# A change to a kernel

A Trainium2 kernel in raw Bass. Each change is traced through the code before it is run; then its result is given, and at the end why.

## The inputs

From the reference program:

~~~python
D_MODEL = 2048
BATCH = 1
SEQ = 256
DEPTH = 1
HEAD_DIM = 128
MOBA_HEADS = 8
MOBA_WIDTH = MOBA_HEADS * HEAD_DIM
MOBA_BLOCK = 256
MOBA_TOPK = 3
MOBA_Q_CHUNK = 16
DN_HEADS = 8
DN_WIDTH = DN_HEADS * HEAD_DIM
DN_CONV = 4
DN_CHUNK = 64
NORM_EPS = 1e-6
IN_SPLITS = (MOBA_WIDTH, MOBA_WIDTH, MOBA_WIDTH, MOBA_WIDTH,
             3 * DN_WIDTH, DN_WIDTH,
             DN_HEADS, DN_HEADS,
             D_MODEL, D_MODEL)
IN_WIDTH = sum(IN_SPLITS)
kernel_name = "moba_gated_deltanet_hybrid"
_drawn_inputs = setup_inputs
def setup_inputs(seed: int = 0) -> dict:
    key = jax.random.key(seed)
    ks = jax.random.split(key, 12)
    f32 = jnp.float32
    nrm = lambda k, shape, scale: jax.random.normal(k, shape, f32) * scale
    x = jax.random.normal(ks[0], (BATCH, SEQ, D_MODEL), f32)
    norm_gain = 1.0 + nrm(ks[1], (DEPTH, D_MODEL), 0.02)
    w_in = nrm(ks[2], (DEPTH, D_MODEL, IN_WIDTH), D_MODEL ** -0.5)
    conv_w = nrm(ks[3], (DEPTH, DN_CONV, 3 * DN_WIDTH), DN_CONV ** -0.5)
    a_log = jnp.log(jax.random.uniform(ks[4], (DEPTH, DN_HEADS), f32, 1.0, 16.0))
    dt = jnp.exp(jax.random.uniform(ks[5], (DEPTH, DN_HEADS), f32, math.log(1e-3), math.log(1e-1)))
    dt_bias = dt + jnp.log(-jnp.expm1(-dt))
    dn_norm_gain = 1.0 + nrm(ks[6], (DEPTH, HEAD_DIM), 0.02)
    w_branch_a = nrm(ks[7], (DEPTH, MOBA_WIDTH, D_MODEL), MOBA_WIDTH ** -0.5)
    w_branch_b = nrm(ks[8], (DEPTH, DN_WIDTH, D_MODEL), DN_WIDTH ** -0.5)
    w_out = nrm(ks[9], (DEPTH, D_MODEL, D_MODEL), D_MODEL ** -0.5)
    final_norm_gain = 1.0 + nrm(ks[10], (D_MODEL,), 0.02)
    return {"x": x, "norm_gain": norm_gain, "w_in": w_in, "conv_w": conv_w,
            "a_log": a_log, "dt_bias": dt_bias, "dn_norm_gain": dn_norm_gain,
            "w_branch_a": w_branch_a, "w_branch_b": w_branch_b, "w_out": w_out,
            "final_norm_gain": final_norm_gain}
def setup_inputs(seed=0):
    import zlib
    import numpy as np
    out = dict(_drawn_inputs(seed))
    spreads = {}
    factors = {'norm_gain': 4.98, 'dn_norm_gain': 8.0, 'final_norm_gain': 2.866}
    for name, (base, spread) in spreads.items():
        noise = np.random.default_rng([zlib.crc32(name.encode()), seed]).standard_normal(out[name].shape)
        drawn = base * np.exp(spread * noise) if base else spread * noise
        out[name] = __import__('jax').numpy.asarray(drawn.astype(out[name].dtype))
    for name, factor in factors.items():
        out[name] = (out[name] * factor).astype(out[name].dtype)
    return out
~~~

## The kernel

This version passes the check below. Parts that the changes do not touch are left out, as marked.

~~~python
from contextlib import ExitStack
import concourse.bass as bass
from concourse import mybir
ALU = mybir.AluOpType
ACT = mybir.ActivationFunctionType
# ... lines 6 to 11 stand in the diff
KT = D // P
H = 8
W = H * P
CH = 512
# ... lines 16 to 20 left out
NC = D // CH
RING = 4
UK = 2
UNITS = 3 * KT // UK
SLOTS = 3 * KT
LEAD = 3
BU = H // UK
OU = KT // UK
FIRST_A = H * UNITS
FIRST_B = FIRST_A + NC * BU
FIRST_O = FIRST_B + NC * BU
LEVELS = 2
BS = 32
EPS = 1e-6
SCALE = float(P) ** -0.5
FAR = -1e30
C_CONV, C_CUM, C_BETA, C_REST, C_SLOPE, C_ALL = 0, 12, 14, 16, 17, 18
# ... lines 38 to 51 stand in the diff
    with ctx:
        def sb(name, shape, dt=F32):
            return ctx.enter_context(nc.sbuf_tensor(name, shape, dt))
        def sem(name):
            return ctx.enter_context(nc.semaphore(name))
# ... lines 57 to 59 left out
        xt_hi = sb("xt_hi", [P, KT, SEQ], F32R)
        xt_lo = sb("xt_lo", [P, KT, SEQ], F32R)
        ya_hi = sb("ya_hi", [P, H, SEQ], F32R)
        ya_lo = sb("ya_lo", [P, H, SEQ], F32R)
        yb_hi = sb("yb_hi", [P, H, SEQ], F32R)
        yb_lo = sb("yb_lo", [P, H, SEQ], F32R)
        wba_parts = yb_hi[:, 0:2, :].rearrange("p a n -> p (a n)").rearrange("p (k e n) -> p k e n", k=KT, e=2)
# ... lines 67 to 73 left out
        ident = sb("ident", [P, P])
# ... lines 75 to 94 left out
        sp = sb("sp", [P, 4, T, H])
# ... lines 96 to 100 left out
        conv = sb("conv", [P, 3, SEQ])
        convs = sb("convs", [P, 3 * SEQ])
        baT = convs[0:4 * H, 2 * SEQ:3 * SEQ]
# ... lines 104 to 134 left out
        yb = sb("yb", [P, T, P])
        mo_nat = sb("mo_nat", [P, T, CH])
        mo_z = sb("mo_z", [P, T, P])
        moT = sb("moT", [P, 2, SEQ])
        sm = sb("sm", [P, 3 * P])
        prob = sb("prob", [P, 3 * P])
# ... lines 141 to 146 stand in the diff
        dn_ps = ctx.enter_context(nc.psum_tensor("dn_ps", [P, 2 * CH], F32))
        mo_ps = ctx.enter_context(nc.psum_tensor("mo_ps", [P, 2 * CH], F32))
        A, B = dn_ps[:, 0:CH], dn_ps[:, CH:2 * CH]
        C, E = mo_ps[:, 0:CH], mo_ps[:, CH:2 * CH]
# ... lines 151 to 182 left out
        xs_set, sub_step, xc_ready = sem("xs_set"), sem("sub_step"), sem("xc_ready")
        xe_ready, xo_ready, xf_ready = sem("xe_ready"), sem("xo_ready"), sem("xf_ready")
        y_done, y_ready, xy_done = sem("y_done"), sem("y_ready"), sem("xy_done")
        y0_done, y0_ready, cross_done, r1_ready, y1_done, y1_ready, o_done = (sem(n) for n in (
# ... lines 187 to 200 stand in the diff
        gain_landed, sum_ready, f_squared = sem("gain_landed"), sem("sum_ready"), sem("f_squared")
        f_total, f_mean, fr_ready, f_gained = (sem(n) for n in (
            "f_total", "f_mean", "fr_ready", "f_gained"))
        last_gained, y_act, y_dve, stored, stored_act = (sem(n) for n in (
# ... lines 205 to 212 left out
        def x_bank(k):
            bank = pj[1][:, 0, :] if k == 1 else [A, B, C, E][k // 2 % 4]
            return bank[:, 0:SEQ] if k < 2 else bank[:, k % 2 * SEQ:(k % 2 + 1) * SEQ]
        def parts(number):
            spare = number - (FIRST_O + NC * OU - RING)
            if spare < 0:
                return w_hi[:, number % RING, :], w_lo[:, number % RING, :]
            cs = slice(spare % 2 * UK * CH, (spare % 2 + 1) * UK * CH)
            return tuple(m[:, :, :].rearrange("p h t -> p (h t)")[:, cs]
# ... lines 222 to 227 stand in the diff
                gate_col = OFF_GATE if first else sp.snap(h * CH + OFF_GATE)
                for j in range(UNITS):
                    slot = j % RING
                    if first and j < XU:
                        cs = slice(j * UK * P, (j + 1) * UK * P)
                        sp.dma_start(x_sb[:, :, cs], x[:, cs].rearrange("(t p) n -> p t n", p=P)
                                     ).then_inc(x_landed[j], 16)
                    used = None if first and j < RING else h * UNITS + j - RING + 1
# ... lines 236 to 241 stand in the diff
                        if j < UNITS // 3 * 2:
                            branch = 1 if j < UNITS // 3 else 0
                            dst = dst.rearrange("p (a n) -> p a n", a=4)
                            src = w_in[r, branch * 4 * W:(branch + 1) * 4 * W].rearrange(
                                "p (a w) -> p a w", a=4)[:, :, bass.ds(head_col, P)]
                        else:
# ... lines 248 to 253 stand in the diff
                        sp.dma_start(wba[:, :].rearrange("p (k n) -> p k n", k=KT),
                                     w_in[:, OFF_BETA:OFF_GATE].rearrange("(k p) n -> p k n", p=P)
                                     ).then_inc(wba_landed, 16)
                    if first and j == 6:
                        sp.dma_start(alog[:, :], a_log.rearrange("(a n) -> a n", a=1).to_broadcast([P, H])
                                     ).then_inc(small_landed, 16)
                        sp.dma_start(dtb[:, :], dt_bias.rearrange("(a n) -> a n", a=1).to_broadcast([P, H])
                                     ).then_inc(small_landed, 16)
                    if first and j == UNITS // 3 * 2:
                        sp.wait_ge(cum_turned, 1)
                        sp.dma_start(cum_rows.rearrange("t (h p) -> (t h) p", p=P), cumT[:, :]).then_inc(cum_stored, 16)
                    if not first and j == 2:
                        sp.wait_ge(cum_stored, 16)
                        sp.dma_start(cum_row[:, :, :], cum_rows[:, bass.ds(head_col, P)].rearrange("(a t) n -> a t n", a=1).to_broadcast([P, T, P])
                                     ).then_inc(cum_landed, 16)
                    if first and j == 8:
                        sp.dma_start(dn_gain[:, :], dn_norm_gain.rearrange("(a n) -> a n", a=1).to_broadcast([P, P])
                                     ).then_inc(gain_row_landed, 16)
            iteration(0, True)
            with sp.Fori(1, H) as h:
                iteration(h, False)
            def chunk(wmat, c, units, first_unit):
                col = c * CH if isinstance(c, int) else sp.snap(c * CH)
                for j in range(units):
                    slot = j % RING
                    sp.wait_ge(lo_ready, c * units + (first_unit + j - RING + 1))
                    for i in reversed(range(UK)):
# ... lines 281 to 287 stand in the diff
            for c in range(NC):
                chunk(w_out, c, OU, FIRST_O)
                if c == 0:
                    sp.wait_ge(merged, T * NC)
                    for j in range(NC):
                        sp.dma_start(gate[:, j, :, :], x[:, j * CH:(j + 1) * CH].rearrange("(t p) n -> p t n", p=P)
                                     ).then_inc(x_again[j], 16)
                    sp.wait_ge(mT_done, 2 * NC)
                    sp.dma_start(gate[:, NC:NC + NC // 2, :, :].rearrange("p c t n -> p (c t n)"),
# ... lines 297 to 299 left out
            for t, count, cs in ((0, 1, (0, n)), (0, 2, (n, D)), (1, 3, (CH, 2 * CH)), (1, 4, (2 * CH, n)), (1, 5, (n, D))):
                sp.wait_ge(y_dve, count)
                src = last[:, t:t + 1, :] if cs[0] == n else gate[:, cs[0] // CH:cs[1] // CH, t, :]
                sp.dma_start(out[t * P:(t + 1) * P, cs[0]:cs[1]].rearrange("p (c n) -> p c n", n=CH),
                             src).then_inc(stored, 16)
            sp.wait_ge(stored, 16 * 5)
            sp.wait_ge(stored_act, 16)
        @block.gpsimd
        def _(pool):
            pool.memset(ident[:, :], 0.0).then_inc(const_step, 1)
            pool.wait_ge(const_step, 1)
            pool.affine_select(out=ident[:, :], in_=ident[:, :], compare_op=ALU.not_equal, fill=1.0, base=0,
# ... lines 312 to 355 left out
            pool.tensor_tensor(blocks_half[:, :], ident[:, :], half[:, 2:3].to_broadcast([P, P]), ALU.mult).then_inc(const_step, 1)
            pool.tensor_tensor(diag[:, 0:64], ident[:, 0:64], ident[:, 64:128], ALU.add).then_inc(const_step, 1)
# ... lines 358 to 386 left out
            def head(h, first):
# ... lines 388 to 394 left out
                row = tabs[:, bass.ds(h, 1), :]
# ... lines 396 to 427 left out
            with pool.Fori(1, H) as h:
# ... lines 429 to 441 left out
        def _(pe):
            def keep_busy(n):
                for _ in range(n):
                    pe.transpose(pj[1][:, 1, 0:P], ident[:, :], ident[:, :])
# ... lines 446 to 448 left out
            pe.transpose(E[:, 0:KT], gains[:, :], ident[0:KT, 0:KT]).then_inc(cols_turned, 1)
            def turn_x(g):
# ... lines 451 to 455 left out
                for q in range(4):
                    k, t = 2 * g + q // 2, q % 2
                    mm = pe.transpose(x_bank(k)[:, t * P:(t + 1) * P], x_sb[:, t, k * P:(k + 1) * P], ident[:, :])
                mm.then_inc(x_turned, 1)
            def unit(slot, number, hi, lo, k0, bank, kt_all, free, between=None):
                pe.wait_ge(lo_ready, number + 1)
                for t in range(T):
                    if k0 == 0:
                        free(t)
                    for i in range(UK):
# ... lines 466 to 470 left out
                        mm = pe.matmul(bank[:, t, :], lo[:, k, tok], w_hi[:, slot, cs], start=False,
                                       stop=(k == kt_all - 1))
                    if t == T - 1:
                        mm.then_inc(unit_used, 1)
                    elif k == kt_all - 1:
                        mm.then_inc(tile0_done, 1)
                    if between is not None:
                        between(t)
            def first_unit():
# ... lines 480 to 482 left out
                for k in range(UK):
# ... lines 484 to 488 left out
                    for t in range(T):
# ... lines 490 to 493 left out
                        mm = pe.matmul(pj[0][:, t, :], xt_lo[:, k, tok], w_hi[:, 0, cs], start=False, stop=False)
                mm.then_inc(unit_used, 1)
                turn_x(2)
            def dn_step(s, h, first=False):
                if s == S_TURN:
                    pe.wait_ge(dn_nat_ready, T * h + T)
                    if not first:
                        pe.wait_ge(yb_ready, T * h)
                    for p in range(3):
                        for t in range(T):
                            mm = pe.transpose(dn_ps[:, (p * T + t) * P:(p * T + t + 1) * P],
                                              dn_nat[:, t, p * P:(p + 1) * P], ident[:, :])
                    mm.then_inc(dn_turned, 1)
                if first and s == S_DEC_FIRST:
                    pe.wait_ge(hs_ready, h + 1)
                    pe.wait_ge(cum_cols_ready, T)
                    pe.transpose(E[0:T * H, 2 * P:3 * P], cum_cols[:, :, :].rearrange("p t h -> p (t h)"), ident[:, :])
                    for t in range(T):
                        mm = pe.transpose(E[:, t * P:(t + 1) * P], hs[:, C_CUM + t:C_CUM + t + 1].to_broadcast([P, P]),
                                          ident[:, :])
                    mm.then_inc(dec_done, 1)
                if s == S_KK:
# ... lines 516 to 523 stand in the diff
                        pe.wait_ge(dsub_ready, 5)
                        pe.wait_ge(cum_turned, 1)
                    else:
                        pe.wait_ge(ya_ready, T * h)
                    for t in range(T):
                        mm = pe.transpose(E[:, t * P:(t + 1) * P], convs[:, t * P:(t + 1) * P], ident[:, :])
                    mm.then_inc(nat_done, 1)
                if s == S_XT:
                    pe.wait_ge(v_ready, (LEVELS + 1) * h + LEVELS)
                    pe.transpose(B[:, 0:P], v[:, :], ident[:, :]).then_inc(vT_done, 1)
# ... lines 534 to 543 left out
                if s == S_Y0:
                    pe.wait_ge(xf_ready, T * h + 1)
                    pe.matmul(A[:, 0:P], xf[:, 0, :], vb[:, 0, :], start=True, stop=True).then_inc(y0_done, 1)
                if s == S_R1:
# ... lines 548 to 550 left out
                if s == S_Y1:
                    pe.wait_ge(r1_ready, h + 1)
                    pe.wait_ge(xf_ready, T * h + T)
                    pe.matmul(A[:, P:2 * P], xf[:, 1, :], r1[:, :], start=True, stop=True).then_inc(y1_done, 1)
                if s == S_O:
# ... lines 556 to 567 stand in the diff
                    pe.wait_ge(vb_ready, T * h + T)
                    for p in range(2):
                        for t in range(T):
                            mm = pe.transpose(C[:, (p * T + t) * P:(p * T + t + 1) * P],
                                              mo_nat[:, t, p * P:(p + 1) * P], ident[:, :])
                    mm.then_inc(mo_turned, 1)
                if s == M_QK:
                    pe.wait_ge(moT_ready, h + 1)
                    pe.wait_ge(q_squared, T * h + T)
                    pe.matmul(E[:, 0:P], moT[:, 0, 0:P], moT[:, 1, 0:P], start=True, stop=True)
                    pe.matmul(E[:, P:3 * P], moT[:, 0, P:2 * P], moT[:, 1, :], start=True, stop=True).then_inc(qk_done, 1)
                if s == M_PT:
                    pe.wait_ge(prob_ready, T * h + T)
                    for i in range(3):
                        mm = pe.transpose(C[:, i * P:(i + 1) * P], prob[:, i * P:(i + 1) * P], ident[:, :])
                    mm.then_inc(pt_done, 1)
                if s == M_PV:
                    pe.wait_ge(pt_ready, h + 1)
                    v = [mo_nat[:, t, 2 * P:3 * P] for t in range(T)]
# ... lines 587 to 597 stand in the diff
                n = 2 * H
                for k in range(KT):
                    pe.matmul(E[0:2 * n, 0:SEQ], wba_parts[:, k, :, :].rearrange("p e n -> p (e n)"), xt_hi[:, k, :],
                              start=(k == 0), stop=False)
                    mm = pe.matmul(E[0:n, 0:SEQ], wba_parts[:, k, 0, :], xt_lo[:, k, :], start=False, stop=(k == KT - 1))
                mm.then_inc(ba_done, 1)
            def beta_decay_turned():
                pe.wait_ge(baT_ready, 1)
                n = 2 * H
                for t in range(T):
                    mm = pe.matmul(C[:, t * n:(t + 1) * n], baT[:, t * P:(t + 1) * P], fold[:, :], start=True, stop=True)
                mm.then_inc(ba_turned, 1)
            def cumulate():
# ... lines 611 to 614 left out
                pe.matmul(C[:, 64:64 + T * H], causal[:, :], g, start=True, stop=True)
                pe.matmul(C[:, 128:128 + T * H], ones[:, :], g, start=True, stop=True)
                pe.matmul(C[:, 192:192 + H], causal_flip[:, :], gl[:, 1, :], start=True, stop=True)
                pe.matmul(C[:, 256:256 + H], flip[:, :], beta[:, 1, :], start=True, stop=True).then_inc(cum_done, 1)
            def iteration(h, first):
                for j in range(1 if first else 0, UNITS):
# ... lines 621 to 634 left out
                    def between(t, j=j):
# ... lines 636 to 638 left out
                        if first and s == 5:
                            pe.wait_ge(taps_landed, 16)
                            pe.transpose(pj[1][:, 0, SEQ:SEQ + 96], rows[:, :], ident[0:96, 0:96]).then_inc(taps_turned, 1)
                        if not first:
                            dn_step(s + SLOTS, h - 1)
                        dn_step(s, h, first)
                        mo_step(s, h, first)
# ... lines 646 to 654 left out
            with pe.Fori(1, H) as h:
                iteration(h, False)
            def branch(c, hi, lo, first_unit, number, dn):
                for j in range(BU):
# ... lines 659 to 665 left out
                    def between(t, j=j):
                        dn_step(dn + T * j + t + SLOTS, H - 1)
                    if c == 0 and j == BU - 1:
                        pe.wait_ge(ya_lo_ready, H)
                    unit(j % RING, first_unit + c * BU + j, hi, lo, UK * j, pj[number % 2], H, free, between)
            for c in range(NC):
                branch(c, ya_hi, ya_lo, FIRST_A, c, 2 * BU * c)
            def turn_merged(c):
# ... lines 674 to 677 left out
                for half in range(2):
                    for q in range(4):
                        i, t = 2 * half + q // 2, q % 2
                        mm = pe.transpose(ps[:, (4 * half + q) * P:(4 * half + q + 1) * P],
                                          gate[:, NC + c, t, i * P:(i + 1) * P], ident[:, :])
                    mm.then_inc(mT_done, 1)
            for c in range(NC):
# ... lines 685 to 689 left out
                for j in range(BU):
                    if c == 0 and j == BU - 1:
                        pe.wait_ge(yb_lo_ready, H)
                    unit(j % RING, FIRST_B + c * BU + j, yb_hi, yb_lo, UK * j, pj[c % 2], H, free)
# ... lines 694 to 709 left out
            for t, units in ((0, range(RING)), (1, range(RING)), (0, range(RING, OU)), (1, range(RING, OU))):
                if units[0] == 0:
                    pe.wait_ge(sum_ready, T * (c - 2) + t + 1)
                tok = slice(t * P, (t + 1) * P)
                for unit_k in units:
# ... lines 715 to 718 left out
                    for i in range(UK):
# ... lines 720 to 723 left out
                        mm = pe.matmul(pj[c % 2][:, t, :], xt_lo[:, k, tok], hi[:, cs], start=False, stop=(k == KT - 1))
                    if t == T - 1:
                        mm.then_inc(unit_used, 1)
                    elif unit_k == OU - 1:
                        mm.then_inc(tile0_done, 1)
        @block.scalar
        def _(act):
            def split(slot, number, landed, first=False):
                act.wait_ge(w_landed[slot], landed - 16 if slot == 0 else landed)
                if not first:
                    act.wait_ge(unit_used, number - RING + 1)
                act.activation(w_hi[:, slot, :], w_raw[:, slot, :], ACT.Copy).then_inc(hi_ready, 1)
            act.wait_ge(ident_made, 1)
            act.activation(fr[:, 0, 0:1], ident[:, 0:1], ACT.Copy).then_inc(table_loaded, 1)
            act.wait_ge(cols_ready, 1)
            for g in range(XU):
                act.wait_ge(x_turned, g + 1)
                for k in (2 * g, 2 * g + 1):
                    act.activation(xt_hi[:, k, :], x_bank(k), ACT.Copy,
                                   scale=cols[:, 96 + k:97 + k]).then_inc(xt_hi_ready, 1)
                    if k == 0:
                        act.wait_ge(first_landed, 16)
                        act.activation(w_hi[:, 0, 0:CH], w_raw[:, 0, 0:CH], ACT.Copy).then_inc(first_hi, 1)
                    if k == 1:
                        act.wait_ge(w_landed[0], 16)
                        act.activation(w_hi[:, 0, CH:], w_raw[:, 0, CH:], ACT.Copy).then_inc(hi_ready, 1)
                if g > 0:
                    split(g % RING, g, (g // RING + 1) * 32, g < RING)
            def start_stats():
                act.wait_ge(wba_landed, 16)
                act.activation(wba_parts[:, :, 0, :], wba[:, :].rearrange("p (k n) -> p k n", k=KT),
                               ACT.Copy).then_inc(wba_hi_ready, 1)
                act.activation(gate[:, NC:NC + NC // 2, :, :].rearrange("p c t n -> p (c t n)"), x_sb[:, 0, :], ACT.Square,
                               accum_out=rx[:, 0:1]).then_inc(x_squared_act, 1)
            def tables():
                act.wait_ge(ba_done, 1)
                act.activation(baT[:, :], E[0:4 * H, 0:SEQ], ACT.Copy).then_inc(baT_ready, 1)
                act.wait_ge(rx_ready, 1)
                act.wait_ge(ba_turned, 1)
                for t in range(T):
                    act.activation(ba[:, t, :], C[:, t * 2 * H:(t + 1) * 2 * H], ACT.Copy,
# ... lines 765 to 767 left out
                act.wait_ge(tab_step, 2)
                act.activation(sp[:, 1, :, :], sp[:, 1, :, :], ACT.Exp).then_inc(tab_act, 1)
                act.wait_ge(small_landed, 32)
# ... lines 771 to 776 stand in the diff
                        act.wait_ge(rx_ready, 1)
                    if not first:
                        act.wait_ge(dn_turned, h)
                        act.wait_ge(dn_z_ready, h)
                        act.wait_ge(o_squared, T * h)
                    for t in range(T):
                        wait_chunk(act, t, 3 * h, UNITS * h + UNITS // 3 - 1)
                        act.activation(dn_nat[:, t, :], pj[0][:, t, :], ACT.Copy,
# ... lines 785 to 788 left out
                if s == S_SILU:
# ... lines 790 to 793 left out
                    act.activation(convs[:, 2 * P:].rearrange("p (a n) -> p a n", n=P)[:, 0:4:3, :],
                                   conv[:, 1:3, SEQ - 1:P - 1:-1], ACT.Silu).then_inc(convs_ready, 1)
                    act.activation(convs[:, 3 * P:5 * P].rearrange("p (a n) -> p a n", n=P),
                                   conv[:, 1:3, 0:P], ACT.Silu).then_inc(convs_ready, 1)
                    if not first:
                        act.wait_ge(yb_ready, T * h)
# ... lines 800 to 807 left out
                if s == S_KK + 2:
# ... lines 809 to 811 left out
                    for t in range(T):
                        act.activation(vb[:, t, :], C[:, t * P:(t + 1) * P], ACT.Copy,
                                       scale=kn[:, 3, t:t + 1]).then_inc(vb_ready, 1)
                if s in S_Y:
                    act.wait_ge(y_done, LEVELS * h + S_Y.index(s) + 1)
                    act.activation(ysb[:, :], A[:, 0:P], ACT.Copy).then_inc(y_ready, 1)
                if s == S_Y0:
# ... lines 819 to 821 left out
                    act.activation(y[:, 0, :], A[:, 0:P], ACT.Copy).then_inc(y0_ready, 1)
                if s == S_Y1:
                    act.wait_ge(y1_done, h + 1)
                    act.activation(y[:, 1, :], A[:, P:2 * P], ACT.Copy).then_inc(y1_ready, 1)
                if s == S_O:
                    act.wait_ge(o_done, h + 1)
                    if not first:
                        act.wait_ge(o_mean, h)
# ... lines 830 to 838 stand in the diff
                    if not first:
                        act.wait_ge(pv_done, h)
                        act.wait_ge(mo_z_ready, h)
                    for t in range(T):
                        wait_chunk(act, t, 3 * h + 1, UNITS * h + 2 * UNITS // 3 - 1)
                        act.activation(mo_nat[:, t, :], pj[1][:, t, :], ACT.Copy,
                                       scale=rx[:, 4 + t:5 + t]).then_inc(mo_nat_ready, 1)
                if s == M_TURN:
                    act.wait_ge(mo_turned, h + 1)
                    act.activation(moT[:, :, :].rearrange("p a t -> p (a t)"), C, ACT.Copy).then_inc(moT_ready, 1)
                    if not first:
                        act.wait_ge(ya_ready, T * h)
                    act.activation(mo_z[:, :, :], mo_nat[:, :, 3 * P:4 * P], ACT.Silu).then_inc(mo_z_ready, 1)
                if s == M_EXP:
                    act.wait_ge(mx_ready, h + 1)
                    if not first:
                        act.wait_ge(rsum_ready, h)
                    act.activation(prob[:, 0:P], sm[:, 0:P], ACT.Exp, bias=mx[:, 0:1], scale=SCALE,
                                   accum_out=mx[:, 2:3]).then_inc(prob_ready, 1)
                    act.activation(prob[:, P:3 * P], sm[:, P:3 * P], ACT.Exp, bias=mx[:, 1:2], scale=SCALE,
                                   accum_out=mx[:, 3:4]).then_inc(prob_ready, 1)
# ... lines 860 to 868 stand in the diff
                act.activation(gate[:, bass.ds(h, 1), t, :].rearrange("p a n -> p (a n)"), pj[0][:, t, :],
                               ACT.Copy, scale=rx[:, 4 + t:5 + t]).then_inc(gate_ready, 1)
            def iteration(h, first):
                for s in range(SLOTS):
                    if first and s == 2 * XU - 6:
                        start_stats()
                    if first and s == 2 * XU - 1:
# ... lines 876 to 881 stand in the diff
                        gates(h, 0)
                    if s == SLOTS - 1:
                        gates(h, 1)
                    n = s // 2 + LEAD
                    if s % 2 == (1 if s >= SLOTS - 2 else 0) and not (first and n < XU):
                        split(n % RING, h * UNITS + n, (h * (UNITS // RING) + n // RING + 1) * 32)
            iteration(0, True)
            with act.Fori(1, H) as h:
                iteration(h, False)
            def tail_split(n):
                if n < FIRST_O + NC * OU - RING:
                    split(n % RING, n, (n // RING + 1) * 32)
                else:
                    slot = n % RING
                    act.wait_ge(w_landed[slot], (n // RING + 1) * 32 - (16 if slot == 0 else 0))
                    act.activation(parts(n)[0], w_raw[:, slot, :], ACT.Copy).then_inc(hi_ready, 1)
# ... lines 898 to 905 stand in the diff
                            act.wait_ge(gate_ready, T * H)
                        act.activation(gate[:, n, :, :], gate[:, n, :, :], ACT.Sigmoid).then_inc(sig_ready, 1)
            def merged_hi(c):
                ps = [dn_ps, mo_ps][c % 2]
                for half in range(2):
                    act.wait_ge(mT_done, 2 * c + half + 1)
                    act.activation(xt_hi[:, 4 * c + 2 * half:4 * c + 2 * half + 2, :].rearrange("p k t -> p (k t)"),
                                   ps[:, half * CH:(half + 1) * CH], ACT.Copy).then_inc(mT_hi_ready, 1)
            for n in range(NC * BU):
                tail_split(FIRST_B + n + LEAD)
                if n % BU == 2 and n > BU:
                    merged_hi(n // BU - 1)
# ... lines 918 to 936 left out
            act.activation(sq[:, 1, 0:SEQ], gate[:, c, 1, 0:SEQ], ACT.Square,
# ... lines 938 to 940 left out
            act.activation(gate[:, 0, 1, :], gate[:, 0, 1, :], ACT.Copy, scale=fr[:, 2, 1:2]).then_inc(y_act, 1)
# ... lines 942 to 944 left out
        def _(dve):
# ... lines 946 to 952 left out
            for g in range(XU):
# ... lines 954 to 965 left out
                if g == 4:
                    dve.wait_ge(taps_turned, 1)
                    dve.tensor_copy(cols[:, 0:96], pj[1][:, 0, SEQ:SEQ + 96]).then_inc(cols_ready, 1)
            def start_stats():
# ... lines 970 to 977 left out
                dve.tensor_tensor(fold[:, :], ident[0:2 * n, 0:n], ident[0:2 * n, n:2 * n], ALU.add).then_inc(wba_lo_ready, 1)
# ... lines 979 to 984 left out
            def tables():
                dve.wait_ge(ba_ready, T)
                dve.wait_ge(small_landed, 32)
                dve.tensor_tensor(sp[:, 0, :, :], ba[:, :, H:2 * H], dtb[:, None, :].to_broadcast([P, T, H]),
                                  ALU.add).then_inc(tab_step, 1)
                dve.wait_ge(tab_step, 1)
                dve.scalar_tensor_tensor(out=sp[:, 1, :, :], in0=sp[:, 0, :, :], scalar=-1.0, in1=sp[:, 0, :, :],
# ... lines 992 to 997 left out
                dve.scalar_tensor_tensor(out=sp[:, 3, :, :], in0=sp[:, 0, :, :], scalar=0.0, in1=sp[:, 2, :, :],
                                         op0=ALU.max, op1=ALU.add).then_inc(tab_step, 1)
                dve.wait_ge(tab_step, 3)
                dve.scalar_tensor_tensor(out=gl[:, :, :], in0=sp[:, 3, :, :], scalar=-1.0,
                                         in1=alog[:, None, :].to_broadcast([P, T, H]), op0=ALU.mult,
                                         op1=ALU.mult).then_inc(g_ready, 1)
            def tables_cumulated():
                dve.wait_ge(const_made, 1)
                dve.wait_ge(cum_done, 1)
                c0 = C[:, 64:64 + T * H].rearrange("p (t h) -> p t h", t=T)
                dve.tensor_copy(cum[:, 0, :, :], c0).then_inc(cum_ready, 1)
                dve.wait_ge(cum_ready, 1)
                dve.tensor_tensor(cum[:, 1, :, :], C[:, 128:128 + T * H].rearrange("p (t h) -> p t h", t=T),
# ... lines 1011 to 1014 left out
                dve.tensor_copy(tabs[:, :, C_CUM + 1], C[:, 192:192 + H]).then_inc(tabs_ready, 1)
                dve.tensor_copy(tabs[:, :, C_BETA], beta[:, 0, :]).then_inc(tabs_ready, 1)
                dve.tensor_copy(tabs[:, :, C_BETA + 1], C[:, 256:256 + H]).then_inc(tabs_ready, 1)
                dve.tensor_copy(tabs[:, :, C_REST], cum[:, 1, 0, :]).then_inc(tabs_ready, 1)
                dve.tensor_copy(cum_cols[:, 0, :], cum[:, 0, 0, :]).then_inc(cum_cols_ready, 1)
                dve.tensor_copy(cum_cols[:, 1, :], C[:, 192:192 + H]).then_inc(cum_cols_ready, 1)
# ... lines 1021 to 1029 left out
            def dn_step(s, h, first=False):
# ... lines 1031 to 1051 left out
                if s in (S_TURN, S_CONV):
# ... lines 1053 to 1057 left out
                    for back in ((0, 1) if s == S_TURN else (2, 3)):
                        for p in range(3):
                            tap = hs[:, C_CONV + 4 * p + 3 - back:C_CONV + 4 * p + 4 - back]
                            u_ = dn_ps[:, p * SEQ:(p + 1) * SEQ]
                            if back == 0:
                                dve.tensor_scalar(conv[:, p, :], u_, tap, None, ALU.mult).then_inc(conv_step, 1)
                            else:
                                dve.wait_ge(conv_step, 12 * h + 3 * (back - 1) + p + 1)
                                dve.scalar_tensor_tensor(out=conv[:, p, back:SEQ], in0=u_[:, 0:SEQ - back], scalar=tap,
                                                         in1=conv[:, p, back:SEQ], op0=ALU.mult,
                                                         op1=ALU.add).then_inc(conv_step, 1)
                if s == S_KK:
# ... lines 1070 to 1074 left out
                    for t, gram in ((0, A[:, K00 * P:(K00 + 1) * P]), (1, B[:, P:2 * P])):
                        dve.tensor_tensor_reduce(xf[:, 1, :] if t else xe[:, :], gram, ident[:, :], 1.0, 0.0, ALU.mult, ALU.add,
# ... lines 1077 to 1089 left out
                    for half, at in ((0, P), (1, 0)):
                        dve.scalar_tensor_tensor(
                            out=kk[:, 2 * half:2 * half + 2, :].rearrange("p b n -> p (b n)"),
                            in0=A[:, half * SEQ:(half + 1) * SEQ], scalar=kn[:, 2, 0:1], in1=rows[:, at:at + SEQ],
# ... lines 1094 to 1143 left out
                if s == S_R1:
# ... lines 1145 to 1148 left out
                if s == S_O + 1:
                    dve.wait_ge(o_squared, T * (h + 1))
                    dve.wait_ge(qn_ready, h + 1)
                    if not first:
                        dve.wait_ge(ro_ready, h)
                    dve.scalar_tensor_tensor(out=ro[:, 0, :], in0=so[:, :], scalar=1.0 / P, in1=qn[:, :],
# ... lines 1155 to 1160 stand in the diff
                                                 in1=dn_z[:, t, :], op0=ALU.mult, op1=ALU.mult).then_inc(yb_ready, 1)
# ... lines 1162 to 1168 stand in the diff
                    dve.wait_ge(qk_done, h + 1)
                    dve.wait_ge(hs_ready, h + 1)
                    if not first:
                        dve.wait_ge(prob_ready, T * h)
                    dve.scalar_tensor_tensor(out=sm[:, :], in0=far[:, :], scalar=hs[:, C_SLOPE:C_SLOPE + 1],
                                             in1=E[:, 0:3 * P], op0=ALU.mult, op1=ALU.add).then_inc(sm_ready, 1)
                    dve.wait_ge(sm_ready, h + 1)
                    dve.tensor_reduce(mx[:, 4:5], sm[:, 0:P], AX_X, ALU.max).then_inc(max_step, 1)
                    dve.tensor_reduce(mx[:, 5:6], sm[:, P:3 * P], AX_X, ALU.max).then_inc(max_step, 1)
                    dve.wait_ge(max_step, 2 * h + 2)
                    dve.tensor_scalar(mx[:, 0:2], mx[:, 4:6], -SCALE, None, ALU.mult).then_inc(mx_ready, 1)
                if s == M_EXP + 1:
                    dve.wait_ge(prob_ready, T * h + T)
                    dve.reciprocal(mx[:, 6:8], mx[:, 2:4]).then_inc(rsum_ready, 1)
                if s == M_PV:
                    dve.wait_ge(pv_done, h + 1)
# ... lines 1185 to 1198 stand in the diff
                    if first and s == 2 * XU - 6:
                        start_stats()
                    if first and s == 2 * XU - 1:
                        tables()
                    if first and s == 2 * XU:
# ... lines 1204 to 1209 stand in the diff
                    if s % 2 == 0 and not (first and n < XU):
                        split(n % RING, h * UNITS + n)
            iteration(0, True)
            with dve.Fori(1, H) as h:
# ... lines 1214 to 1221 left out
            def gate_a(c):
                for t in range(T):
                    wait_chunk(dve, t, 3 * H + c, FIRST_A + BU * c + BU - 1)
                    dve.wait_ge(sig_ready, c + 1)
                    dve.tensor_tensor(gate[:, c, t, :], gate[:, c, t, :], pj[c % 2][:, t, :], ALU.mult).then_inc(a_gated, 1)
            def gate_b(c):
                for t in range(T):
                    wait_chunk(dve, t, 3 * H + NC + c, FIRST_B + BU * c + BU - 1)
                    g = gate[:, NC + c, t, :]
                    dve.tensor_tensor(g, g, pj[c % 2][:, t, :], ALU.mult).then_inc(b_gated, 1)
                    dve.wait_ge(b_gated, T * c + t + 1)
                    dve.tensor_tensor(g, g, gate[:, c, t, :], ALU.add).then_inc(merged, 1)
# ... lines 1234 to 1241 stand in the diff
                ps = [dn_ps, mo_ps][c % 2]
                for half in range(2):
                    dve.wait_ge(mT_hi_ready, 2 * c + half + 1)
# ... lines 1245 to 1248 left out
            for n in range(NC * BU):
# ... lines 1250 to 1252 left out
                if n % BU == 0 and n > 0:
                    gate_b(n // BU - 1)
                if n % BU == 2 and n > BU:
                    merged_lo(n // BU - 1)
# ... lines 1257 to 1292 left out
            for cs in (slice(0, SEQ), slice(SEQ, CH)):
# ... lines 1294 to 1296 left out
            dve.tensor_tensor_reduce(dn_nat[:, 0, 0:SEQ], g, g, 1.0 / D, 0.0, ALU.mult, ALU.add,
# ... lines 1298 to 1311 left out
def kernel(**inputs):
# ... lines 1313 to 1324 left out
    o = nc.dram_tensor("out_dram", (SEQ, D), F32, kind="ExternalOutput").ap()
    build(nc, *args, o)
    r = _run(nc, [arrays], core_ids=[0])
    return r.results[0]["out_dram"].reshape(1, SEQ, D)
~~~

## The check

Each version is built for the chip and then run in the instruction-level simulator with its race detector on. The run must end, and the outputs must be finite and agree with the reference within bounds. A version can fail by a data race, a semaphore race, a deadlock, NaN or inf, wrong values, a read of memory that it has not written, or a refusal by the build. The simulator fills memory that was never written with NaN and refuses most reads of bytes that still belong to an earlier tile. The race detector takes semaphore waits and drains, with what follows from them, as order. Queue order serves between TensorE's matmuls and transposes, except in the row-tile case below; on another engine it does not order a compute instruction's write after an earlier compute instruction's read, whatever the distance. It also counts as data races, when nothing orders them, two engines on one PSUM bank and 32-partition quadrant, reads included; two matmuls from different row tiles of one tiling mode into one bank and quadrant; and two Pool instructions in which different Q7 cores both read or both write the same 16 partitions, the cores being counted from each operand's start partition. A wait on an engine's compute instruction covers its earlier compute instructions. Most reads of SBUF or PSUM bytes last written under another tensor's name are refused, padding included.

## Change 1, to the kernel above

~~~diff
--- before.py
+++ after.py
@@ -6,6 +6,7 @@
 AX_X = mybir.AxisListType.X
 F32 = mybir.dt.float32
 F32R = mybir.dt.float32r
+U16 = mybir.dt.uint16
 P = 128
 SEQ, D = 256, 2048
 T = SEQ // P
@@ -38,14 +39,15 @@
 XU = KT // UK
 S_DEC, S_TURN, S_CONV, S_SILU, S_KK = 16, 18, 20, 22, 24
 S_DEC_FIRST = 20
+J_YA, J_YB = 6, 15
 SUB = {29: (0, 2), 30: (2, 4), 31: (4, 7), 32: (7, 9), 33: (9, 12), 34: (12, 14), 35: (14, 17), 36: (17, 19), 37: (19, 22),
        38: (22, 23), 39: (23, 26), 40: (26, 28), 41: (28, 31)}
 S_V = 41
 S_Y, S_XY, S_XT = [44, 50], [46, 52], 48
-S_Y0, S_R1, S_Y1, S_O, S_YT = 55, 57, 59, 61, 66
+S_Y0, S_R1, S_Y1, S_O, S_YB, S_YT = 55, 57, 59, 61, 64, 68
 Q00, Q01, K01, K00, Q11, K11 = range(6)
 D01R, D00, D01, D11, D11R = range(5)
-M_NAT, M_TURN, M_QK, M_EXP, M_PT, M_PV, M_YT = 32, 36, 38, 40, 42, 44, 46
+M_NAT, M_TURN, M_QK, M_EXP, M_PT, M_PV, M_YA, M_YT = 32, 36, 38, 40, 42, 44, 46, 51
 def build(nc, x, norm_gain, w_in, conv_w, a_log, dt_bias, dn_norm_gain, w_a, w_b, w_out,
           final_gain, out):
     ctx = ExitStack()
@@ -141,6 +143,9 @@
         probT = sb("probT", [P, 3 * P])
         mx = sb("mx", [P, 8])
         ya = sb("ya", [P, T, P])
+        halves = sb("halves", [P, 2, T * P], U16)
+        halvesT = sb("halvesT", [P, 2 * T, P], U16)
+        yT = sb("yT", [P, T * P])
         fs = sb("fs", [P, T, NC + 1])
         fr = sb("fr", [P, 3, T])
         pj = [ctx.enter_context(nc.psum_tensor(f"pj{i}", [P, T, CH], F32)) for i in range(2)]
@@ -187,14 +192,16 @@
             "y0_done", "y0_ready", "cross_done", "r1_ready", "y1_done", "y1_ready", "o_done"))
         o_squared, o_mean, ro_ready, yb_ready = (sem(n) for n in (
             "o_squared", "o_mean", "ro_ready", "yb_ready"))
-        ybT_done, yb_hi_ready, yb_lo_ready = sem("ybT_done"), sem("yb_hi_ready"), sem("yb_lo_ready")
+        yb_hi_ready, yb_lo_ready = sem("yb_hi_ready"), sem("yb_lo_ready")
+        ya_halves, yb_halves, ya_landed, yb_landed = (sem(n) for n in ("ya_halves", "yb_halves", "ya_landed", "yb_landed"))
+        yaT_ready, ybT_ready = sem("yaT_ready"), sem("ybT_ready")
         mo_z_ready, mo_turned, moT_ready, qk_done = (sem(n) for n in (
             "mo_z_ready", "mo_turned", "moT_ready", "qk_done"))
         sm_ready, mx_ready, prob_ready, rsum_ready = (sem(n) for n in (
             "sm_ready", "mx_ready", "prob_ready", "rsum_ready"))
         max_step = sem("max_step")
         pt_done, pt_ready, pv_done, ya_ready = sem("pt_done"), sem("pt_ready"), sem("pv_done"), sem("ya_ready")
-        yaT_done, ya_hi_ready, ya_lo_ready = sem("yaT_done"), sem("ya_hi_ready"), sem("ya_lo_ready")
+        ya_hi_ready, ya_lo_ready = sem("ya_hi_ready"), sem("ya_lo_ready")
         sig_ready, a_gated, b_gated, merged = sem("sig_ready"), sem("a_gated"), sem("b_gated"), sem("merged")
         mT_done, mT_hi_ready, mT_lo_ready = sem("mT_done"), sem("mT_hi_ready"), sem("mT_lo_ready")
         x_again = [sem(f"x_again{i}") for i in range(NC)]
@@ -222,6 +229,8 @@
                          for m in ((ya_hi, ya_lo), (yb_hi, yb_lo))[spare // 2])
         @block.sync
         def _(sp):
+            def turn_by_dma(landed):
+                sp.dma_start_transpose(halvesT[:, :, :], halves[:, :, :].rearrange("p e n -> p (e n)")).then_inc(landed, 16)
             sp.dma_start(gains[:, :], norm_gain.rearrange("(k c) -> k c", c=P)).then_inc(rows_landed, 16)
             def iteration(h, first):
                 head_col = h * P if first else sp.snap(h * P)
@@ -236,6 +245,10 @@
                     k = (j % (KT // UK)) * UK
                     if used is not None:
                         sp.wait_ge(lo_ready, used)
+                    if not first and j == J_YA:
+                        sp.wait_ge(ya_halves, h)
+                    if not first and j == J_YB:
+                        sp.wait_ge(yb_halves, h)
                     for i in range(UK) if first and j == 0 else reversed(range(UK)):
                         r = slice((k + i) * P, (k + i + 1) * P)
                         dst = w_raw[:, slot, i * CH:(i + 1) * CH]
@@ -248,6 +261,10 @@
                             src = w_in[r, bass.ds(gate_col, CH)]
                         landed = first_landed if first and j == 0 and i == 0 else w_landed[slot]
                         sp.dma_start(dst, src).then_inc(landed, 16)
+                    if not first and j == J_YA:
+                        turn_by_dma(ya_landed)
+                    if not first and j == J_YB:
+                        turn_by_dma(yb_landed)
                     if first and j == 1:
                         sp.dma_start(rows[:, :], conv_w.rearrange("j (b c) -> (j b) c", c=P)).then_inc(taps_landed, 16)
                     if first and j == 5:
@@ -281,7 +298,13 @@
                         k = UK * j + i
                         sp.dma_start(w_raw[:, slot, i * CH:(i + 1) * CH],
                                      wmat[k * P:(k + 1) * P, bass.ds(col, CH)]).then_inc(w_landed[slot], 16)
-            with sp.Fori(0, NC) as c:
+                    if wmat is w_a and c * units + j == J_YA:
+                        sp.wait_ge(ya_halves, H)
+                        turn_by_dma(ya_landed)
+                    if wmat is w_a and c * units + j == J_YB:
+                        sp.wait_ge(yb_halves, H)
+                        turn_by_dma(yb_landed)
+            for c in range(NC):
                 chunk(w_a, c, BU, FIRST_A)
             with sp.Fori(0, NC) as c:
                 chunk(w_b, c, BU, FIRST_B)
@@ -516,8 +539,6 @@
                     pe.wait_ge(convs_ready, 3 * (h + 1))
                     pe.matmul(A, convs[:, 3 * P:4 * P], convs[:, 0:4 * P], start=True, stop=True)
                     pe.matmul(B[:, 0:2 * P], convs[:, 2 * P:3 * P], convs[:, P:3 * P], start=True, stop=True).then_inc(kk_done, 1)
-                    if not first:
-                        pe.wait_ge(yb_lo_ready, h)
                     for t in range(T):
                         pe.transpose(C[:, t * P:(t + 1) * P], convs[:, (4 + t) * P:(5 + t) * P], ident[:, :])
                     if first:
@@ -556,12 +577,6 @@
                     pe.wait_ge(y1_ready, h + 1)
                     pe.matmul(B[:, 2 * P:3 * P], kk[:, Q01, :], y[:, 0, :], start=True, stop=False)
                     pe.matmul(B[:, 2 * P:3 * P], kk[:, Q11, :], y[:, 1, :], start=False, stop=True).then_inc(o_done, 1)
-                if s == S_YT:
-                    pe.wait_ge(yb_ready, T * h + T)
-                    pe.wait_ge(ya_lo_ready, h + 1)
-                    for t in range(T):
-                        mm = pe.transpose(C[:, t * P:(t + 1) * P], yb[:, t, :], ident[:, :])
-                    mm.then_inc(ybT_done, 1)
             def mo_step(s, h, first=False):
                 if s == M_TURN:
                     pe.wait_ge(mo_nat_ready, T * h + T)
@@ -587,11 +602,6 @@
                     pe.matmul(E[:, 0:P], probT[:, 0:P], v[0], start=True, stop=True)
                     pe.matmul(E[:, P:2 * P], probT[:, P:2 * P], v[0], start=True, stop=False)
                     pe.matmul(E[:, P:2 * P], probT[:, 2 * P:3 * P], v[1], start=False, stop=True).then_inc(pv_done, 1)
-                if s == M_YT:
-                    pe.wait_ge(ya_ready, T * h + T)
-                    for t in range(T):
-                        mm = pe.transpose(C[:, t * P:(t + 1) * P], ya[:, t, :], ident[:, :])
-                    mm.then_inc(yaT_done, 1)
             def beta_decay_inputs():
                 pe.wait_ge(wba_hi_ready, 1)
                 pe.wait_ge(wba_lo_ready, 2)
@@ -771,6 +781,11 @@
                 act.activation(alog[:, :], alog[:, :], ACT.Exp).then_inc(tab_act, 1)
                 act.wait_ge(tab_act, 2)
                 act.activation(sp[:, 2, :, :], sp[:, 1, :, :], ACT.Ln, bias=ones[:, 0:1]).then_inc(tab_act, 1)
+            def halves_of(m):
+                return m.bitcast(U16).rearrange("p (n e) -> p e n", e=2)
+            def turned_back(ready):
+                act.activation(halves_of(yT[:, :]), halvesT[:, :, :].rearrange("p (e t) n -> p e (t n)", e=2), ACT.Copy
+                               ).then_inc(ready, 1)
             def dn_step(s, h, first=False):
                 if s == S_TURN - 2:
                     if first:
@@ -830,9 +845,16 @@
                     for t in range(T):
                         act.activation(dn_nat[:, t, P:2 * P], B[:, (1 + t) * P:(2 + t) * P], ACT.Square,
                                        accum_out=so[:, t:t + 1]).then_inc(o_squared, 1)
+                if s == S_YB:
+                    act.wait_ge(yb_ready, T * h + T)
+                    act.wait_ge(ya_landed, 16 * h + 16)
+                    act.activation(halves[:, :, :], halves_of(yb[:, :, :].rearrange("p t n -> p (t n)")), ACT.Copy).then_inc(yb_halves, 1)
                 if s == S_YT:
-                    act.wait_ge(ybT_done, h + 1)
-                    act.activation(yb_hi[:, bass.ds(h, 1), :].rearrange("p a n -> p (a n)"), C[:, 0:SEQ],
+                    act.wait_ge(yb_landed, 16 * h + 16)
+                    act.wait_ge(ya_lo_ready, h + 1)
+                    turned_back(ybT_ready)
+                    act.wait_ge(ybT_ready, h + 1)
+                    act.activation(yb_hi[:, bass.ds(h, 1), :].rearrange("p a n -> p (a n)"), yT[:, :],
                                    ACT.Copy).then_inc(yb_hi_ready, 1)
             def mo_step(s, h, first=False):
                 if s == M_NAT:
@@ -860,9 +882,18 @@
                 if s == M_PT:
                     act.wait_ge(pt_done, h + 1)
                     act.activation(probT[:, :], C[:, 0:3 * P], ACT.Copy).then_inc(pt_ready, 1)
+                if s == M_YA:
+                    act.wait_ge(ya_ready, T * h + T)
+                    if not first:
+                        act.wait_ge(yb_landed, 16 * h)
+                    act.activation(halves[:, :, :], halves_of(ya[:, :, :].rearrange("p t n -> p (t n)")), ACT.Copy).then_inc(ya_halves, 1)
                 if s == M_YT:
-                    act.wait_ge(yaT_done, h + 1)
-                    act.activation(ya_hi[:, bass.ds(h, 1), :].rearrange("p a n -> p (a n)"), C[:, 0:SEQ],
+                    act.wait_ge(ya_landed, 16 * h + 16)
+                    if not first:
+                        act.wait_ge(yb_lo_ready, h)
+                    turned_back(yaT_ready)
+                    act.wait_ge(yaT_ready, h + 1)
+                    act.activation(ya_hi[:, bass.ds(h, 1), :].rearrange("p a n -> p (a n)"), yT[:, :],
                                    ACT.Copy).then_inc(ya_hi_ready, 1)
             def gates(h, t):
                 wait_chunk(act, t, 3 * h + 2, UNITS * h + UNITS - 1)
@@ -876,6 +907,7 @@
                         tables()
                     if not first:
                         dn_step(s + SLOTS, h - 1)
+                        mo_step(s + SLOTS, h - 1)
                     dn_step(s, h, first)
                     mo_step(s, h, first)
                     if s == SLOTS - 2:
@@ -898,8 +930,10 @@
             for c in range(NC):
                 for j in range(BU):
                     dn_step(2 * BU * c + 2 * j + SLOTS, H - 1)
+                    mo_step(2 * BU * c + 2 * j + SLOTS, H - 1)
                     tail_split(FIRST_A + BU * c + j + LEAD)
                     dn_step(2 * BU * c + 2 * j + 1 + SLOTS, H - 1)
+                    mo_step(2 * BU * c + 2 * j + 1 + SLOTS, H - 1)
                     n = BU * c + j - 5
                     if 0 <= n < NG:
                         if n == 0:
@@ -1155,6 +1189,8 @@
                                              op0=ALU.mult, op1=ALU.add).then_inc(o_mean, 1)
                     dve.wait_ge(dn_zg_ready, h + 1)
                     dve.wait_ge(ro_ready, h + 1)
+                    if not first:
+                        dve.wait_ge(yb_halves, h)
                     r = ro[:, 1, :]
                     for t in range(T):
                         dve.scalar_tensor_tensor(out=yb[:, t, :], in0=B[:, (1 + t) * P:(2 + t) * P], scalar=r[:, t:t + 1],
@@ -1162,7 +1198,7 @@
                 if s == S_YT + 1:
                     dve.wait_ge(yb_hi_ready, h + 1)
                     hd = bass.ds(h, 1)
-                    dve.tensor_tensor(yb_lo[:, hd, :], C[:, 0:SEQ].rearrange("p (a n) -> p a n", a=1),
+                    dve.tensor_tensor(yb_lo[:, hd, :], yT[:, :].rearrange("p (a n) -> p a n", a=1),
                                       yb_hi[:, hd, :].bitcast(F32), ALU.subtract).then_inc(yb_lo_ready, 1)
             def mo_step(s, h, first=False):
                 if s == M_QK:
@@ -1185,14 +1221,14 @@
                     dve.wait_ge(rsum_ready, h + 1)
                     dve.wait_ge(mo_z_ready, h + 1)
                     if not first:
-                        dve.wait_ge(yaT_done, h)
+                        dve.wait_ge(ya_halves, h)
                     for t in range(T):
                         dve.scalar_tensor_tensor(out=ya[:, t, :], in0=E[:, t * P:(t + 1) * P], scalar=mx[:, 6 + t:7 + t],
                                                  in1=mo_z[:, t, :], op0=ALU.mult, op1=ALU.mult).then_inc(ya_ready, 1)
                 if s == M_YT:
                     dve.wait_ge(ya_hi_ready, h + 1)
                     hd = bass.ds(h, 1)
-                    dve.tensor_tensor(ya_lo[:, hd, :], C[:, 0:SEQ].rearrange("p (a n) -> p a n", a=1),
+                    dve.tensor_tensor(ya_lo[:, hd, :], yT[:, :].rearrange("p (a n) -> p a n", a=1),
                                       ya_hi[:, hd, :].bitcast(F32), ALU.subtract).then_inc(ya_lo_ready, 1)
             def iteration(h, first):
                 for s in range(SLOTS):
@@ -1204,6 +1240,7 @@
                         tables_cumulated()
                     if not first:
                         dn_step(s + SLOTS, h - 1)
+                        mo_step(s + SLOTS, h - 1)
                     dn_step(s, h, first)
                     mo_step(s, h, first)
                     n = s // 2 + LEAD
@@ -1234,8 +1271,10 @@
             for c in range(NC):
                 for j in range(BU):
                     dn_step(2 * BU * c + 2 * j + SLOTS, H - 1)
+                    mo_step(2 * BU * c + 2 * j + SLOTS, H - 1)
                     tail_split(FIRST_A + BU * c + j + LEAD)
                     dn_step(2 * BU * c + 2 * j + 1 + SLOTS, H - 1)
+                    mo_step(2 * BU * c + 2 * j + 1 + SLOTS, H - 1)
                     if c > 0 and j == 1:
                         gate_a(c - 1)
             def merged_lo(c):
~~~

### Trace

1. Hunks in order.
 - Constants: `U16`, `J_YA, J_YB = 6, 15`, `S_YB = 64`; S_YT moves 66→68, `M_YA = 46`, M_YT moves 46→51.
 - SBUF: `halves`, `halvesT` (U16), `yT` (fp32).
 - Semaphores: `ybT_done`, `yaT_done` go; six come.
 - SP: `turn_by_dma`, waits and transposes at j 6 and 15, the same in w_a chunks, whose loop is now Python.
 - PE: the `yb_lo_ready` wait at S_KK and both Y transposes into C go.
 - ACT: `halves_of`, `turned_back`, steps YB, YA, both YT; `mo_step(s + SLOTS, h - 1)`.
 - DVE: `yb_halves` and `ya_halves` waits, lo parts from `yT`, delayed `mo_step`.

2. Layout. `halves` is [128, 2, 256]: column e·256+t·128+d holds half e of token block t, feature d. Flattened it is [128, 512]. The transpose gives `halvesT[d, 2e+t, token]`. `turned_back` groups "(e t) n" into e, (t n) and writes `yT` half e at t·128+token. That is y transposed, in the same layout as the old C[:, 0:SEQ]. Both halves return to their places.

3. Exactness. Do raw halves survive ScalarE? Its arithmetic is fp32, and an unsigned 16-bit value is at most 65535, which fp32 holds exactly. Copy without scale preserves it. The accesses are SBUF to SBUF, so the PSUM narrow-write limit does not arise, and the starts are 2-byte aligned.

4. DMA legality. The Trainium skill's DMA page asks that a plain DMA transpose be issued from SP or ACT, with a 2-byte dtype, an SBUF destination, 32-byte alignment and a partition count that is a multiple of 16. SP, U16, 128 partitions and 1024-byte rows fit. All transposes are on SP, and ya and yb turns are separated by ACT waits, so the two-stream corruption that page warns of is absent. The builder's exact shape check for a [128, 4, 128] output is not printed.

5. Space. The growth is 1024+1024+1024 bytes per partition. Many allocations are left out, so the total cannot be formed. Semaphores grow by four net.

6. Deadlock for ya in a loop trip, h=1. ACT reaches M_YA (s=46) of trip 0, waits `ya_ready` 2 (DVE, s=44), and raises `ya_halves` to 1. SP at j=6 of trip 1 needs `lo_ready` 24+3=27, that is unit 26. DVE splits n=26 at s=46 and ACT at s=47 of trip 0. SP then sees `ya_halves` ≥ 1, issues the weights and the turn. ACT waits at s=3 of trip 1 for `ya_landed` 16. Nothing SP needs lies beyond s=3, and every trip has the same offsets.

7. Deadlock for yb, h=1. DVE writes yb at 62−48=14. ACT at s=16 waits `yb_ready` 2 and `ya_landed` 16, raises `yb_halves` to 1, then splits n=11. SP at j=15 needs `lo_ready` 24+12=36, unit 35, n=11, split by ACT and DVE at s=16. ACT needs `yb_landed` 16 at s=20. Its splits at s=18 use n=12, whose weights SP issued before j=15. No cycle appears.

8. Tail. Index 6 is c=1, j=2: `lo_ready` 4+192+2−3=195, unit 194, split at the end of trip 7. ACT's step 51 is c=0, j=1, so SP can get there. Index 15 is c=3, j=3: `lo_ready` 204, unit 203, split at index 8, straight after step 64. Step 68 is index 10. Step 69 is reached at DVE as well. PE waits `ya_lo_ready` 8 at index 3, after units 192 to 194; SP's turn needs none of those later units. The counts reach 128 on both landed semaphores.

9. WAR on `halves`. M_YA waits `yb_landed` 16h, the previous head's turn; S_YB waits `ya_landed` 16h+16. In the first trip there is no earlier user. Each DMA read has landed before ACT overwrites, and the DMA itself started only after the ACT semaphore.

10. WAR on `halvesT`. SP's ya DMA waits `ya_halves`, raised at s=46, after ACT's `turned_back` of the previous yb at s=20. SP's yb DMA waits `yb_halves` from s=16, after the ya read at s=3. A wait on ACT covers its earlier instructions, which closes this.

11. `yT`. Readers are the ACT hi copy and the DVE subtraction. The yb write waits `ya_lo_ready` h+1; DVE raised it after `ya_hi_ready`. The ya write waits `yb_lo_ready` h, for h=0 zero. RAW on ACT is guarded by `yaT_ready`/`ybT_ready` h+1. DVE's read follows `ya_hi_ready`, which lies behind the ACT write.

12. `ya` and `yb`. DVE overwrites them after `ya_halves` h and `yb_halves` h, both of which complete after the ACT reads of the former head.

13. Removed PE waits, bank C. Remaining readers of C in a head are ACT's vb, moT and probT copies. M_TURN waits `vb_ready`, M_QK waits `moT_ready`, M_PV waits `pt_ready`. So the next S_KK write to C is ordered without `yb_lo_ready`.

14. Bank E and B. The old M_YT waited `ya_ready` T·h+T. S_KK of the next head still waits `ya_ready` T·h. For head 7, could `turn_merged` overwrite E early? PE waits `ya_lo_ready` 8 in branch c=0, and DVE's increment comes after its E reads. B is guarded at S_TURN by `yb_ready`; for head 7, PE later waits `yb_lo_ready` H, though its first merged turn sits in lines left out at 694 to 709. DVE's `lo_ready` for units past index 7 also covers the yb instructions at step 62.

15. Does PE see ya parts of heads 0 to 5 at FIRST_A, with its S_YT wait gone? Unit 192 waits `lo_ready` 193, a DVE split late in trip 7, after DVE's ya_lo of head 6 at s=3 of that trip. The same holds for yb at FIRST_B; j=3 has explicit waits.

16. `wba_parts` lies in `yb_hi`. ACT overwrites it at s=20 of trip 1; the old cover through `ybT_done` is gone. ACT waited `ba_done` in `tables()`, and PE's last read raised it. Closed.

17. Semaphore races. Each landed semaphore has one DMA in flight: the next issue requires an ACT increment that follows ACT's wait for the previous 16. Halves counters rise from ACT alone. Delayed `mo_step` calls reach only 51, so no step runs twice.

18. Forecast. No fault survives. The riskiest access is the DMA write of `halvesT` over ACT's older read; `sp.wait_ge(ya_halves, h)` and its yb twin close it. Residual risk is the unseen space total, the builder's transpose form and omitted waits. The version is expected to pass.

Verdict before the run: it passes the check (chance of passing: 77 in 100).

### Result

The version passed the check. It also gave the right result on a Trainium2 chip.

## Why change 1 passed

A near version deadlocked:

~~~text
DeadlockException: Deadlock detected!
simulate(): machine quiescent with 7 timeline(s) still parked — deadlock:
  The program has branches, so an instruction said to be still to come may never run.
  Core 0: PE is stuck at I-1859 (EventSemaphore, just before kernel.py:492): ya_lo_ready (Sem231) is 7 and must be >= 8. Everything found on this core that adds to it has run; DVE I-3805 (TensorTensor, kernel.py:1230) is the last in program order.
  Core 0: PL is stuck at I-848 (TensorTensor, kernel.py:406): o_mean (Sem206) is 7 and must be >= 8. DVE I-4338 (TensorScalarPtr, kernel.py:1187) would add 1, but comes 10 instructions after I-4321, where DVE is stuck.
[cut]
~~~

From that version to this one:

~~~diff
--- before.py
+++ after.py
@@ -299,12 +299,12 @@
                         sp.dma_start(w_raw[:, slot, i * CH:(i + 1) * CH],
                                      wmat[k * P:(k + 1) * P, bass.ds(col, CH)]).then_inc(w_landed[slot], 16)
+                    if wmat is w_a and c * units + j == J_YA:
+                        sp.wait_ge(ya_halves, H)
+                        turn_by_dma(ya_landed)
+                    if wmat is w_a and c * units + j == J_YB:
+                        sp.wait_ge(yb_halves, H)
+                        turn_by_dma(yb_landed)
             for c in range(NC):
                 chunk(w_a, c, BU, FIRST_A)
-                if c == 1:
-                    sp.wait_ge(ya_halves, H)
-                    turn_by_dma(ya_landed)
-                if c == 3:
-                    sp.wait_ge(yb_halves, H)
-                    turn_by_dma(yb_landed)
             with sp.Fori(0, NC) as c:
                 chunk(w_b, c, BU, FIRST_B)
@@ -934,4 +934,5 @@
                     tail_split(FIRST_A + BU * c + j + LEAD)
                     dn_step(2 * BU * c + 2 * j + 1 + SLOTS, H - 1)
+                    mo_step(2 * BU * c + 2 * j + 1 + SLOTS, H - 1)
                     n = BU * c + j - 5
                     if 0 <= n < NG:
@@ -1274,4 +1275,5 @@
                     tail_split(FIRST_A + BU * c + j + LEAD)
                     dn_step(2 * BU * c + 2 * j + 1 + SLOTS, H - 1)
+                    mo_step(2 * BU * c + 2 * j + 1 + SLOTS, H - 1)
                     if c > 0 and j == 1:
                         gate_a(c - 1)
~~~

The decisive place is the tail after the last `Fori` trip. `M_YT` is now 51, past the 48 slots of a trip, so head 7's last ya step exists only if the tail calls it. There 51 = 2 * 1 + 1 + `SLOTS`: it is reached only by the odd call, `mo_step(2 * BU * c + 2 * j + 1 + SLOTS, H - 1)`, at c = 0, j = 1. That call is needed on ACT, which fills `yT` and raises `ya_hi_ready`, and on DVE, which raises `ya_lo_ready`.

The near version had only the even calls. Heads 0 to 6 were served by the loop's delayed `mo_step`, giving 7, and PE's `pe.wait_ge(ya_lo_ready, H)` needs 8. The message agrees: `ya_lo_ready` "is 7 and must be >= 8", and everything found that adds to it "has run". No eighth increment exists. Pool waits on `o_mean`, whose next increment lies behind a parked DVE, likely a consequence.

The code decides this rule: each delayed step must be called once for every head, the last included. The SP side also holds: at index 6 it needs `lo_ready` 195, met by DVE's split of unit 194 in trip 7, before ACT needs `ya_landed` 128.

The trace in hindsight. The forecast was right. Step 8 decided it, placing ACT's step 51 at c = 0, j = 1 and PE's wait for 8 at index 3; step 17 leaned on the same delayed calls. Step 14 is false in "DVE's lo_ready for units past index 7 also covers the yb instructions at step 62": units 200 and 201 are split at indices 5 and 6, before step 62 at index 7, and the first split behind it is unit 202. The merged turns come later, so the finding stands. Step 14 also rested on left-out lines for head 7's first merged turn. The build and run settle the doubts of steps 4 and 5 on the transpose form and space, and the chip result supports the exactness of step 3.

To carry over. When a step of a software-pipelined loop moves past the trip length, check that the tail after the loop calls it for the last head on every engine that has a part in it, odd slot numbers as well as even.
